# A change to a kernel

A Trainium2 kernel in raw Bass. Each change is traced through the code before it is run; then its result is given, and at the end why.

## The inputs

From the reference program:

~~~python
D_MODEL = 1024
BATCH = 1
SEQ = 512
DEPTH = 1
DEC_BATCH = 8
DEC_SEQ = 4
PAST_LEN = 1024
PAGE_SIZE = 128
HEAD_DIM = 64
FOX_HEADS = 8
DSW_HEADS = 8
FOX_W = FOX_HEADS * HEAD_DIM
DSW_W = DSW_HEADS * HEAD_DIM
DSW_WINDOWS = (128, 512, 2048)
DSW_DILATIONS = (1, 4, 16)
DSW_TAPS = DSW_WINDOWS[0] // DSW_DILATIONS[0] + 1
DSW_MAX_WINDOW = max(DSW_WINDOWS)
FFN_HIDDEN = ((8 * D_MODEL + 3 * 256 - 1) // (3 * 256)) * 256
Q_BLOCK = 128
ROPE_THETA = 10000.0
RMS_EPS = 1e-6
SCALE = HEAD_DIM ** -0.5
FORGET_BIAS_BASE = 2.0
IN_SIZES = (FOX_W, FOX_W, FOX_W, FOX_HEADS, DSW_W, DSW_W, DSW_W, D_MODEL, D_MODEL)
IN_COLS = sum(IN_SIZES)
kernel_name = "fox_dilated_window_hybrid_step"
_drawn_inputs = setup_inputs
def setup_inputs(seed: int = 0) -> dict:
    key = jax.random.key(seed)
    ks = iter(jax.random.split(key, 32))
    f32 = jnp.float32
    def nrm(shape, scale=1.0):
        return scale * jax.random.normal(next(ks), shape, f32)
    n_pages = PAST_LEN // PAGE_SIZE
    n_phys = (5 * DEC_BATCH * n_pages + 3) // 4
    win = min(DSW_MAX_WINDOW, PAST_LEN)
    inp = {}
    inp["x_prompt"] = nrm((BATCH, SEQ, D_MODEL))
    inp["x_sample"] = nrm((DEC_BATCH, DEC_SEQ, D_MODEL))
    inp["cache_k_fox"] = nrm((DEPTH, n_phys, PAGE_SIZE, FOX_HEADS, HEAD_DIM))
    inp["cache_v_fox"] = nrm((DEPTH, n_phys, PAGE_SIZE, FOX_HEADS, HEAD_DIM))
    inp["cache_logf_fox"] = jax.nn.log_sigmoid(
        FORGET_BIAS_BASE + 2.0 * jax.random.uniform(next(ks), (DEPTH, n_phys, PAGE_SIZE, FOX_HEADS), f32)
        + nrm((DEPTH, n_phys, PAGE_SIZE, FOX_HEADS), 0.5))
    inp["state_k_dsw"] = nrm((DEPTH, DEC_BATCH, win, DSW_HEADS, HEAD_DIM))
    inp["state_v_dsw"] = nrm((DEPTH, DEC_BATCH, win, DSW_HEADS, HEAD_DIM))
    inp["page_table"] = jax.random.permutation(next(ks), n_phys)[:DEC_BATCH * n_pages].reshape(
        DEC_BATCH, n_pages).astype(jnp.int32)
    inp["norm1_g"] = 1.0 + nrm((DEPTH, D_MODEL), 0.02)
    inp["w_in"] = nrm((DEPTH, D_MODEL, IN_COLS), D_MODEL ** -0.5)
    inp["b_f"] = FORGET_BIAS_BASE + 2.0 * jax.random.uniform(next(ks), (DEPTH, FOX_HEADS), f32)
    inp["q_norm_fox"] = 1.0 + nrm((DEPTH, HEAD_DIM), 0.02)
    inp["k_norm_fox"] = 1.0 + nrm((DEPTH, HEAD_DIM), 0.02)
    inp["q_norm_dsw"] = 1.0 + nrm((DEPTH, HEAD_DIM), 0.02)
    inp["k_norm_dsw"] = 1.0 + nrm((DEPTH, HEAD_DIM), 0.02)
    inp["w_o_fox"] = nrm((DEPTH, FOX_W, D_MODEL), FOX_W ** -0.5)
    inp["w_o_dsw"] = nrm((DEPTH, DSW_W, D_MODEL), DSW_W ** -0.5)
    inp["w_out"] = nrm((DEPTH, D_MODEL, D_MODEL), D_MODEL ** -0.5)
    inp["norm2_g"] = 1.0 + nrm((DEPTH, D_MODEL), 0.02)
    inp["w_gate"] = nrm((DEPTH, D_MODEL, FFN_HIDDEN), D_MODEL ** -0.5)
    inp["w_up"] = nrm((DEPTH, D_MODEL, FFN_HIDDEN), D_MODEL ** -0.5)
    inp["w_down"] = nrm((DEPTH, FFN_HIDDEN, D_MODEL), FFN_HIDDEN ** -0.5)
    return inp
def setup_inputs(seed=0):
    import zlib
    import numpy as np
    out = dict(_drawn_inputs(seed))
    spreads = {}
    factors = {'cache_logf_fox': 3.939,
     'norm1_g': 2.825,
     'q_norm_fox': 8.0,
     'k_norm_fox': 2.821,
     'q_norm_dsw': 8.0,
     'k_norm_dsw': 3.01,
     'norm2_g': 3.91}
    for name, (base, spread) in spreads.items():
        noise = np.random.default_rng([zlib.crc32(name.encode()), seed]).standard_normal(out[name].shape)
        drawn = base * np.exp(spread * noise) if base else spread * noise
        out[name] = __import__('jax').numpy.asarray(drawn.astype(out[name].dtype))
    for name, factor in factors.items():
        out[name] = (out[name] * factor).astype(out[name].dtype)
    return out
~~~

## The kernel

This version passes the check below. Parts that the changes do not touch are left out, as marked.

~~~python
import concourse.bass as bass
from concourse import mybir
from contextlib import ExitStack
D, TP, DB, DS = 1024, 512, 8, 4
TS = DB * DS
T = TP + TS
HALF = T // 2
KT = D // 128
HD, H = 64, 8
W = H * HD
NPAIR = W // 128
FFN, KF = 2816, 22
PAST, PAGE = 1024, 128
NPG = PAST // PAGE
# ... lines 15 to 18 left out
NCH = [NPG + 1, 6]
NALL = NCH[0] + NCH[1]
NKF = 3
KD = KF // 2
PASSES = ((0, 0), (0, 1), (1, 0))
COL_F, COL_G = 3 * W, 3 * W + H + 3 * W
BLOCKS = [W, 0, 3 * W + H + W, 3 * W + H, 2 * W, 3 * W + H + 2 * W]
C_ID, C_MEAN, C_ONE, C_TRI, C_NTRI, C_LC, C_COS, C_SIN, C_DM, C_FM = 0, 128, 256, 384, 512, 1408, 1920, 2240, 2560, 2584
C_END = 2588
def program(nc, x_prompt, x_sample, cache_k, cache_v, cache_lf, state_k, state_v, page_table, norm1_g, w_in, b_f,
# ... lines 29 to 31 left out
    ALU, ACT, AX = mybir.AluOpType, mybir.ActivationFunctionType, mybir.AxisListType
    ds = bass.ds
    ctx = ExitStack()
    with ctx:
        ctx.enter_context(nc.allow_non_contiguous_dma(reason="small parameter vectors"))
        names = set()
        def sem(name):
            return ctx.enter_context(nc.semaphore(name))
# ... lines 40 to 42 left out
        cur = [0]
# ... lines 44 to 48 left out
        def put(shape, at=None, part=128):
            n = 1
            for s in shape:
                n *= s
            if at is None:
                at = cur[0]
                cur[0] += n + -n % 8
            assert at + n <= ARENA, (at, n)
            count[0] += 1
            return shaped(nc.alloc_sbuf_tensor_at(f"buffer{count[0]}", [part, n], f32, offset=arena_at + 4 * at)[:, :], shape)
        def put_r(name, shape, at):
            n = 1
            for s in shape:
                n *= s
            assert at + n <= ARENA, (at, n)
            t = nc.alloc_sbuf_tensor_at(name, [128, n], mybir.dt.float32r, offset=arena_at + 4 * at)
            return shaped(t[:, :], shape)
        cp = put([C_END + 4])
        ident = cp[:, C_ID:C_ID + 128]
        mean1 = cp[:, C_MEAN:C_MEAN + 128]
        ones = cp[:, C_ONE:C_ONE + 128]
        tri = cp[:, C_TRI:C_TRI + 128]
        ntri = cp[:, C_NTRI:C_NTRI + 896]
        logc = cp[:, C_LC:C_LC + 512]
        cosr = cp[:, C_COS:C_COS + 320].rearrange("p (t d) -> p t d", d=64)
        sinr = cp[:, C_SIN:C_SIN + 320].rearrange("p (t d) -> p t d", d=64)
        dmask = cp[:, C_DM:C_DM + 24].rearrange("p (c q) -> p c q", q=4)
# ... lines 76 to 82 stand in the diff
        g1 = put([KT])
        g2 = put([KT])
        bf = put([H])
        ptab = put([64]).bitcast(i32)
        rstd = put([T])
        ssq = put([5])
        rst = put([5])
# ... lines 90 to 95 stand in the diff
        mx = put([4, 1])
        mx2 = put([4, 1])
        negm = put([4, 1])
        rs = put([4, 1])
        rinv = put([4, 1])
        xT = put([KT, T])
        X2at = cur[0]
        put([2 * KT * T + 96])
        X2f = put_r("x_split", [2 * KT * T + 96], X2at)
        X2 = X2f[:, 0:2 * KT * T].rearrange("p (a k n) -> p a k n", a=2, k=KT)
        Z = cur[0]
        WQ = put([2, 4, W], Z)
        WQs = put_r("wqkv_split", [2, 2, 4, W], Z + 4096)
# ... lines 109 to 124 left out
        AT = put([2, NPAIR, T], Z + 27792)
        WR = put([4, 1024], Z)
        WS = put_r("w_split", [2, 2, 1024], Z + 4096)
        zg = put([16, T], Z + 8192)
        Vf = put([NCH[0], W], Z + 16896)
        Vd = put([NCH[1], W], Z + 21504)
        Kr = put([5, W], Z + 24576)
        Kx = put([4, W], Z + 2048)
        lfp = put([NCH[0], H], Z + 27136)
        cneg = put([NCH[0], H], Z + 27208)
# ... lines 135 to 152 stand in the diff
        bank = [ctx.enter_context(nc.psum_tensor(f"bank{i}", [128, 512], f32)) for i in range(8)]
        def key_slot(ch):
            return ch % NKF if ch < NCH[0] else NKF + ch - NCH[0]
        def key_rows(ch):
# ... lines 157 to 172 left out
        wd_v = w_down[0].rearrange("(k p) n -> p k n", p=128)
# ... lines 174 to 176 left out
        c_in, p_in, id_in, g_in, f_in = sem("consts_in"), sem("params_in"), sem("ident_in"), sem("norm1_g_in"), sem("wf_in")
        x_in = [sem(f"x_in{t}") for t in range(5)]
        xT_ps, xT_sb, xs_ps, xs_ok, xsh_ok = sem("xT_in_psum"), sem("xT_ready"), sem("xsT_in_psum"), sem("xsT_scaled"), sem("xs_hi")
        ss_ok, std_ok, rst_ok, dgx_ok, rb_ps, rb_ok, xn_ok = [sem("n1_" + s) for s in ("summed", "std", "rstd", "rstd_diag", "rstd_bc_psum", "rstd_bc", "xn_ready")]
        fT_ps, fT_ok, wfg_ok, pad_ok, zn_ok = sem("fT_in_psum"), sem("fT_copied"), sem("wf_scaled"), sem("pads_zeroed"), sem("gate_normed")
        sq2_ok, sq2_used, std2_ok, rstd2_ok, u_ok = [sem("n2_" + s) for s in ("squared", "summed", "std", "rstd", "u_ready")]
        z_init, eps_ok = sem("zeroed"), sem("eps_laid")
# ... lines 184 to 190 stand in the diff
        st_k = sem("rows_stored")
        st_lf = sem("logf_stored")
        sts = sem("sample_rows_stored")
        cT_ps, cT_sb, cb_ps, cb_sb, nd_ok = sem("cT_in_psum"), sem("cT_ready"), sem("c_in_psum"), sem("negc_ready"), sem("ndiag_ready")
        Qs_ok = sem("Qs_ready")
        s_ps, s_mx, s_nm, p_ok, pt_ps, pt_a, pt_v, o_ps, r_ok, a_ok, at_ps, at_ok = [sem("pa_" + s) for s in (
            "scores", "max_step", "negmax", "probs", "probsT_psum", "probsT_act", "probsT_dve", "out_psum", "recip",
            "out_rows", "outT_psum", "outT_ready")]
        vf_in, l_in, vd_in = [sem(s) for s in ("vfox_in", "lfox_in", "vdsw_in")]
        k_in = [sem(f"keys_in{s}") for s in range(NKF + NCH[1])]
        w_in_ = [sem(f"w_in{s}") for s in range(4)]
        wh_ok, wl_ok, prod_ps, g_ok = sem("w_hi"), sem("w_lo"), sem("product_halves"), sem("gate_copied")
        cc_ps, cc_ok = sem("sc_in_psum"), sem("sc_ready")
        kt_ps, kt_a, kt_v, ktq = sem("skT_psum"), sem("skT_act"), sem("skT_dve"), sem("skT_used")
# ... lines 205 to 210 stand in the diff
        wd_in = [sem(f"wd_in{s}") for s in range(2)]
        dh_ok, dl_ok = sem("wd_hi"), sem("wd_lo")
        d_ps, y_ok, yt_ps, yst_ok = sem("down_out"), sem("yT_ready"), sem("y_in_psum"), sem("y_rows_ready")
        y_st = [sem(f"y_stored{s}") for s in range(2)]
# ... lines 215 to 217 left out
        def _(sp):
            sp.dma_start(ident, cpack[:, C_ID:C_ID + 128]).then_inc(id_in, 16)
# ... lines 220 to 222 left out
            def shift(b):
                sp.dma_start(kds_v[b, 0:PAST - DS], sk_v[b, DS:PAST]).then_inc(cpy, 16)
                sp.dma_start(vds_v[b, 0:PAST - DS], sv_v[b, DS:PAST]).then_inc(cpy, 16)
            for n in range(12):
                blk, kh = n // 2, n % 2
                if n >= 2:
                    sp.wait_ge(wql_ok, n - 1)
                sp.dma_start(WQ[:, n % 2], win_v[:, 4 * kh:4 * kh + 4, BLOCKS[blk]:BLOCKS[blk] + W]).then_inc(wq_in[n % 2], 16)
# ... lines 231 to 238 left out
            sp.wait_ge(z_init, 9)
            ring = lambda s: WR[:, s].rearrange("p (k n) -> p k n", n=128)
            def pages(b, first):
# ... lines 242 to 244 left out
                sp.dma_start(lfp[0:DS, NPG, :], lfs_v[ds(b, 1)].rearrange("a g n -> (a g) n")).then_inc(l_in, 16)
# ... lines 246 to 259 left out
                for n in range(4):
                    if not first:
                        sp.wait_ge(kt_ps, b * NALL - NCH[1] + n + 1)
# ... lines 263 to 267 left out
                if not first:
                    sp.wait_ge(wl_ok, 2 * b)
# ... lines 270 to 272 left out
                for n in range(NPG):
                    sp.dma_start(Vf[:, n, :], cv_v[ds(page[n], 1)].rearrange("a g n -> (a g) n")).then_inc(vf_in, 16)
                sp.dma_start(Vf[0:DS, NPG, :], vfs_v[ds(b, 1)].rearrange("a g n -> (a g) n")).then_inc(vf_in, 16)
                if not first:
                    sp.wait_ge(so_ps, 2 * b)
                for n in range(4):
                    sp.dma_start(Vd[:, n, :], sv_v[ds(b, 1), 512 + 128 * n:640 + 128 * n].rearrange("a g n -> (a g) n")).then_inc(vd_in, 16)
                sp.dma_start(Vd[:, 4, :], sv_v[ds(b, 1), 0:512].rearrange("a (g r) n -> (a g) r n", r=16)[:, 0:4, :]).then_inc(vd_in, 16)
                sp.dma_start(Vd[0:DS, 5, :], vds_v[ds(b, 1), PAST - DS:PAST].rearrange("a g n -> (a g) n")).then_inc(vd_in, 16)
            pages(0, True)
            with sp.Fori(1, DB) as b:
                pages(b, False)
            for m in range(8):
                if m < 2:
                    sp.wait_ge(wl_ok, 16 + m - 1)
                elif m < 4:
                    sp.wait_ge(kt_ps, DB * NALL)
                else:
                    sp.wait_ge(wl_ok, 16 + m - 3)
# ... lines 292 to 310 stand in the diff
            sp.wait_ge(st_lf, 16)
            sp.wait_ge(sts, 16 * 5)
        @block.gpsimd
        def _(pool):
            nc.gpsimd.memset(epsc, EPS).then_inc(eps_ok, 1)
            nc.gpsimd.memset(Qs, 0.0).then_inc(z_init, 1)
            nc.gpsimd.memset(lfx, 0.0).then_inc(z_init, 1)
            nc.gpsimd.memset(ssum, 1.0).then_inc(z_init, 1)
            nc.gpsimd.memset(ssq, 1.0).then_inc(pad_ok, 1)
            nc.gpsimd.memset(X2f[:, 2 * KT * T:].bitcast(f32), 0.0).then_inc(pad_ok, 1)
            nc.gpsimd.memset(fT[0:8], 0.0).then_inc(pad_ok, 1)
            pool.dma_start(sel[0:8], selin.rearrange("h (a c) -> h a c", c=128)).then_inc(p_in, 16)
            for n, g in enumerate((kn_f, qn_f, kn_d, qn_d)):
# ... lines 324 to 326 left out
            pool.dma_start(g2, norm2_g[0].rearrange("(k p) -> p k", p=128)).then_inc(p_in, 16)
# ... lines 328 to 330 left out
            for blk, out_p, out_s in ((0, kfp_v, kfs_v), (2, kdp_v, kds_v)):
# ... lines 332 to 335 left out
                else:
                    pool.dma_start(out_s[:, PAST - DS:PAST, :], rows[0:TS, blk, 4, :]).then_inc(sts, 16)
            for k, out_p, out_s in ((0, vfp_v, vfs_v), (1, vdp_v, vds_v)):
                pool.wait_ge(z_used, 5 * (4 + k) + 5)
                pool.dma_start(out_p, vrows[:, 0:4, k * W:(k + 1) * W]).then_inc(st_k, 16)
                if k == 0:
                    pool.dma_start(out_s.rearrange("b s n -> (b s) n"), vrows[0:TS, 4, k * W:(k + 1) * W]).then_inc(sts, 16)
                else:
                    pool.dma_start(out_s[:, PAST - DS:PAST, :], vrows[0:TS, 4, k * W:(k + 1) * W]).then_inc(sts, 16)
            pool.wait_ge(tr_a, 8)
            pool.wait_ge(tr_v, 8)
            pool.wait_ge(z_init, 3)
            for k in range(2):
                for j in range(2):
                    nc.gpsimd.tensor_copy(Qs[64 * j:64 * j + 64, k, :, :, j, :],
                                          qkT[64 * j:64 * j + 64, 8 + 4 * k:12 + 4 * k, TP:T].rearrange("p c (b q) -> p b c q", q=DS)).then_inc(Qs_ok, 1)
            pool.wait_ge(Qs_ok, 4)
            for h in range(H):
                pool.wait_ge(cb_sb, h + 1)
                nc.gpsimd.tensor_tensor(ndiag[:, h], negc[:, h].rearrange("p (c n) -> p c n", n=128),
# ... lines 356 to 362 stand in the diff
            nc.gpsimd.memset(key_rows(NALL - 1), 0.0).then_inc(z_init, 1)
            pool.wait_ge(rb_ok, 2)
            for n in range(16):
                pool.wait_ge(g_ok, 2 * n + 2)
                nc.gpsimd.tensor_tensor(zg[:, n, :], zg[:, n, :], rstd, ALU.mult).then_inc(zn_ok, 1)
        @block.scalar
        def _(act):
            def stds(used, ok, dst):
                act.wait_ge(used, KT)
                for hf in range(2):
                    nc.scalar.activation(dst[:, hf * HALF:(hf + 1) * HALF], bank[6 + hf][:, 0:HALF], ACT.Sqrt, bias=epsc).then_inc(ok, 1)
            def hi(dst, src, whole, n, done):
                act.wait_ge(whole, n)
                nc.scalar.copy(dst, src).then_inc(done, 1)
# ... lines 377 to 391 left out
            nc.scalar.activation(ssq, ssq, ACT.Sqrt, bias=epsc, scale=1.0 / D).then_inc(std_ok, 1)
            act.wait_ge(g_in, 16)
            act.wait_ge(xs_ok, 1)
            nc.scalar.copy(X2[:, 0, :, TP:T], xgs).then_inc(xsh_ok, 1)
            for k in range(KT):
                act.wait_ge(xT_ps, k + 1)
                nc.scalar.activation(X2[:, 0, k, 0:TP], bank[k][:, :], ACT.Copy, scale=g1[:, k:k + 1]).then_inc(xh_ok, 1)
# ... lines 399 to 449 left out
            for u in range(0, 16, 2):
# ... lines 451 to 454 left out
                b0 = 2 * (u % 3)
# ... lines 456 to 486 left out
            def w_hi(c, s, first=False, gates=False):
                if isinstance(c, int) and c < 16 or gates:
                    act.wait_ge(w_in_[s], 16 * (c - s) + 32)
                else:
                    act.wait_ge(w_in_[s], 8 * (c - s) - 128 + (256 if s < 2 else 0) + 32)
                if not first:
                    act.wait_ge(prod_ps, 2 * c - 2)
                nc.scalar.copy(WS[:, s % 2, 0], WR[:, s]).then_inc(wh_ok, 1)
            def gate(b, s, hf):
                act.wait_ge(prod_ps, 4 * b + 2 * s + hf + 1)
                act.wait_ge(c_in, 16)
                nc.scalar.copy(zg[:, ds(2 * b + s, 1), hf * HALF:(hf + 1) * HALF].rearrange("p a n -> p (a n)"),
                               bank[6 + hf][:, 0:HALF]).then_inc(g_ok, 1)
            act.wait_ge(z_init, 9)
# ... lines 501 to 503 left out
            def batch(b, first=False, last=False):
# ... lines 505 to 513 left out
                nc.scalar.activation(S1, S1, ACT.Exp).then_inc(sp_ok, 1)
# ... lines 515 to 521 left out
            w_hi(0, 0, True)
# ... lines 523 to 525 left out
            with act.Fori(1, DB - 1) as b:
                batch(b)
            batch(DB - 1, last=True)
            w_hi(17, 1)
            for k in range(2 * NPAIR):
                hi(Ahl[:, 0, k], AT[:, k // NPAIR, k % NPAIR], sat_ok, 4 * DB, ah_ok)
            for m in range(8):
                act.wait_ge(zn_ok, m + 9)
# ... lines 534 to 565 stand in the diff
                if not last:
                    w_hi(c + 3, (2 * s + 3) % 4)
            with act.Fori(0, KF // 2 - 1) as i:
                for s in range(2):
# ... lines 570 to 576 stand in the diff
                if warm:
                    act.wait_ge(y_st[s], 32 * (m // 2) if isinstance(m, int) else 0)
                nc.scalar.copy(yst[:, s, 0:4, :], bank[4 + 2 * s][:, :].rearrange("p (t n) -> p t n", n=128))
                nc.scalar.copy(yst[0:TS, s, 4, :], bank[5 + 2 * s][0:TS, 0:128]).then_inc(yst_ok, 1)
# ... lines 581 to 583 left out
            for m in range(8):
                for n in (2 * m + 2, 2 * m + 3):
                    if n < 16:
                        d_hi(n)
# ... lines 588 to 591 left out
                act.wait_ge(y_st[s], 32 * 4)
        @block.vector
        def _(dve):
            V = nc.vector
# ... lines 596 to 612 stand in the diff
            V.tensor_tensor(xgs, xs_rows, g1.rearrange("p (k e) -> p k e", e=1).to_broadcast([128, KT, TS]), ALU.mult).then_inc(xs_ok, 1)
            V.tensor_copy(xT[:, :, TP:T], xs_rows).then_inc(xs_ok, 1)
            dve.wait_ge(xs_ok, 1)
            lo(X2[:, 1, :, TP:T], xgs, X2[:, 0, :, TP:T], xsh_ok, 1, xn_ok)
            for k in range(KT):
                dve.wait_ge(xh_ok, k + 1)
                V.scalar_tensor_tensor(X2[:, 1, k, 0:TP], bank[k][:, :], g1[:, k:k + 1], X2[:, 0, k, 0:TP].bitcast(f32), ALU.mult, ALU.subtract).then_inc(xn_ok, 1)
            wq_lo = lambda n: lo(WQs[:, n % 2, 1], WQ[:, n % 2], WQs[:, n % 2, 0], wqh_ok, n + 1, wql_ok)
            wq_lo(0)
            dve.wait_ge(std_ok, 1)
            V.reciprocal(rst, ssq).then_inc(rst_ok, 1)
            dve.wait_ge(rst_ok, 1)
            for t in range(5):
                V.tensor_scalar(dgx[:, t, :], ident, rst[:, t:t + 1], None, ALU.mult).then_inc(dgx_ok, 1)
            wq_lo(1)
            dve.wait_ge(f_in, 16)
            V.tensor_tensor(wf, wf, g1.rearrange("p (k e) -> p k e", e=1).to_broadcast([128, KT, H]), ALU.mult).then_inc(wfg_ok, 1)
            def forget_bias():
                dve.wait_ge(f_ps, 1)
                for t in range(5):
                    P = PT_[t]
                    V.scalar_tensor_tensor(lfx[0:P, t, :], bank[5][0:P, t * H:(t + 1) * H], rst[0:P, t:t + 1], bf[0:P], ALU.mult, ALU.add).then_inc(lfx_ok, 1)
                dve.wait_ge(lfx_ok, 5)
                V.scalar_tensor_tensor(lfe, lfx, -1.0, lfx, ALU.mult, ALU.max).then_inc(lfx_ok, 1)
                V.tensor_scalar(lfa, lfx, 0.0, None, ALU.min).then_inc(lf_ok, 1)
            def forget_log():
                dve.wait_ge(lf_ok, 1)
                dve.wait_ge(lfe_ok, 2)
                V.tensor_tensor(lfx, lfa, lfe, ALU.subtract).then_inc(lf_ok, 2)
            dve.wait_ge(c_in, 16)
            dve.wait_ge(p_in, 16 * N_PARAM)
            dve.wait_ge(z_init, 3)
            def norm_block(blk, rope, i0):
                wq_lo(2 * blk + 2)
                for t in range(5):
                    P = PT_[t]
                    dve.wait_ge(zs_ok, 5 * blk + t + 1)
                    V.reduce_sum(ssum[0:P, blk, t, :], sq[0:P, t % 2, 0:W].rearrange("p (h d) -> p h d", d=HD), AX.X).then_inc(zs_sum, 1)
# ... lines 651 to 687 left out
            for u in range(1, 16, 2):
# ... lines 689 to 692 left out
                b0 = 2 * (u % 3)
# ... lines 694 to 697 left out
            def step(p, u, kind, first=False, last=False):
                if not last:
# ... lines 700 to 726 left out
                    V.tensor_scalar(negm[:, e], last_mx[:, e], -1.0, None, ALU.mult).then_inc(s_nm, 1)
# ... lines 728 to 732 left out
                if not (first and u < 2):
                    v = (u - 2) % 8
                    n = 8 * p + u - 2
                    V.reciprocal(rinv[:, v % 4], rs[:, v % 4]).then_inc(r_ok, 1)
# ... lines 737 to 740 left out
                    V.tensor_scalar(Arow[:, (v // 2) % 2, 64 * (v % 2):64 * (v % 2) + 64], bank[4 + v % 2][:, 0:HD], rinv[:, v % 4], None, ALU.mult).then_inc(a_ok, 1)
            for p in range(8):
                for u in range(8):
                    step(p, u, FOX if p < 4 else DSW, first=p == 0)
            for u in range(2):
                step(8, u, DSW, last=True)
# ... lines 747 to 754 stand in the diff
            dve.wait_ge(z_init, 9)
            w_lo(0, 0)
            def keysT(b, ch):
# ... lines 758 to 762 left out
            def batch(b, last=False):
# ... lines 764 to 770 left out
                V.tensor_tensor(hq(S1)[:, part[0]], sc[:, part[0]], cneg.rearrange("p c (h e) -> p c h e", e=1).to_broadcast([128, NCH[0], H, DS]), ALU.add).then_inc(s1_ok, 1)
                V.tensor_tensor(hq(S1)[:, part[1]], sc[:, part[1]], dmask.rearrange("p c (e q) -> p c e q", e=1).to_broadcast([128, NCH[1], H, DS]), ALU.add).then_inc(s1_ok, 1)
                dve.wait_ge(s1_ok, 3 * b + 1)
                V.tensor_tensor(hq(S1)[:, NPG], hq(S1)[:, NPG], fmask.rearrange("p (a q) -> p a q", a=1).to_broadcast([128, H, DS]), ALU.add).then_inc(s1_ok, 1)
                dve.wait_ge(s1_ok, 3 * b + 3)
                for k in range(2):
                    V.reduce_max(mp[:, 32 * k:32 * k + 32], S1[:, part[k]].rearrange("p c n -> p n c"), AX.X).then_inc(mp_ok, 1)
# ... lines 778 to 781 left out
                V.reduce_max(mcol[0:64], bank[5][0:64, 0:128], AX.X).then_inc(m_col, 1)
                dve.wait_ge(m_col, b + 1)
                V.tensor_scalar(dg[0:64], ident[0:64, 0:64], mcol[0:64], None, ALU.mult).then_inc(dg_ok, 1)
                dve.wait_ge(mb_ps, b + 1)
                for k in range(2):
                    V.tensor_tensor(S1[:, part[k]], S1[:, part[k]], bank[5][:, 32 * k:32 * k + 32].rearrange("p (a n) -> p a n", a=1).to_broadcast([128, NCH[k], 32]), ALU.subtract).then_inc(sub_ok, 1)
# ... lines 788 to 801 stand in the diff
                        V.tensor_copy(AT[64 * j:64 * j + 64, k, :, ds(TP + b * DS, DS)], own(k, j)).then_inc(sat_ok, 1)
                keys_next(9)
                w_lo(2 * b + 2, 0)
# ... lines 805 to 809 left out
            with dve.Fori(1, DB - 1) as b:
                batch(b)
            batch(DB - 1, last=True)
            w_lo(17, 1)
            for k in range(2 * NPAIR):
                lo(Ahl[:, 1, k], AT[:, k // NPAIR, k % NPAIR], Ahl[:, 0, k], ah_ok, k + 1, al_ok)
            for m in range(8):
                c0, b0 = 16 + m, 4 * (m % 2)
                dve.wait_ge(prod_ps, 2 * c0 + 2)
                dve.wait_ge(sg_ok, m + 1)
                if m >= 1:
                    dve.wait_ge(mt_ok, m)
                for k in range(2):
                    for hf in range(2):
                        c = slice(hf * HALF, (hf + 1) * HALF)
                        V.tensor_tensor(tg[:, k, c], zg[:, m + 8 * k, c], bank[b0 + 2 * k + hf][:, 0:HALF], ALU.mult).then_inc(tg_ok, 1)
# ... lines 826 to 832 stand in the diff
                    w_lo(26 + m, (26 + m) % 4)
                dve.wait_ge(prod_ps, 2 * (24 + m) + 2)
                for hf in range(2):
# ... lines 836 to 872 stand in the diff
                    if n < 16:
                        d_lo(n)
                dve.wait_ge(d_ps, 2 * m + 2)
                if m >= 2:
                    dve.wait_ge(yt_ps, m - 1)
                for hf in range(2):
                    c = slice(hf * HALF, (hf + 1) * HALF)
                    i = V.tensor_tensor(yT[:, m % 2, c], xT[:, m, c], bank[2 * (m % 2) + hf][:, 0:HALF], ALU.add)
                i.then_inc(y_ok, 1)
        @block.tensor
        def _(pe):
            mm = nc.tensor.matmul
            def halves(banks, w, src, ks, done, first=True, last=True):
                for hf in range(2):
                    for n, (a, b) in enumerate(PASSES):
                        for e, k in enumerate(ks):
                            x = mm(banks[hf][:, 0:HALF], w(a, e), src[:, b, k, hf * HALF:(hf + 1) * HALF],
                                   start=(first and n == 0 and e == 0), stop=(last and n == 2 and e == len(ks) - 1))
                    if done is not None:
                        x.then_inc(done, 1)
                return x
            pe.wait_ge(id_in, 16)
            pe.wait_ge(x_in[4], 16)
            for k in range(KT):
                i = nc.tensor.transpose(bank[7][:, k * TS:(k + 1) * TS], xrow[0:TS, 4, k * 128:(k + 1) * 128], ident[0:TS, 0:TS])
            i.then_inc(xs_ps, 1)
            for t in range(4):
                pe.wait_ge(x_in[t], 16)
                for k in range(KT):
                    if t == 0 and k == 7:
                        pe.wait_ge(xs_ok, 2)
# ... lines 904 to 915 stand in the diff
            def qkv(blk, first):
                for kh in range(2):
                    pe.wait_ge(wql_ok, 2 * blk + kh + 1)
                    for t in range(5):
                        if not first and kh == 0:
                            pe.wait_ge(z_used, 5 * blk + t - 4)
                        if first and kh == 0:
                            pe.wait_ge(xT_sb, t + 1)
                            pe.wait_ge(xn_ok, 5 if t < 4 else KT + 1)
                        for n, (a, b) in enumerate(PASSES):
                            for k in range(4):
                                x = mm(bank[t][:, :], x_tile(a, 4 * kh + k, t), WQs[:, kh, b, k, :],
                                       start=(kh == 0 and n == 0 and k == 0), stop=(kh == 1 and n == 2 and k == 3))
# ... lines 929 to 931 left out
            pe.wait_ge(xT_sb, KT)
# ... lines 933 to 937 left out
            mm(bank[7][:, 0:TS], ones[0:TS], dgx[0:TS, 4, 0:TS], start=True, stop=True).then_inc(rb_ps, 1)
# ... lines 939 to 955 left out
            for u in range(16):
                blk, c = u // 4, u % 4
                b0 = 2 * (u % 3)
# ... lines 959 to 1021 left out
            def keys_T(b, ch, first):
# ... lines 1023 to 1029 left out
                pe.wait_ge(k_in[key_slot(ch)], 16 * (NCH[0] // NKF * b + ch // NKF if ch < NCH[0] else b) + 16)
# ... lines 1031 to 1040 left out
            def gate_wait(b, s, hf, first):
                if hf == 0:
                    pe.wait_ge(wl_ok, 2 * b + s + 1)
                if not (first and s == 0):
                    pe.wait_ge(g_ok, 4 * b + 2 * s + hf - 1)
            def gate(s, n):
                hf, p, k = n // 24, n // 8 % 3, n % 8
                a, b = PASSES[p]
                x = mm(bank[6 + hf][:, 0:HALF], WS[:, s, a, k * 128:(k + 1) * 128], X2[:, b, k, hf * HALF:(hf + 1) * HALF], start=(n % 24 == 0), stop=(n % 24 == 23))
                if n % 24 == 23:
                    x.then_inc(prod_ps, 1)
# ... lines 1052 to 1056 left out
            def sums_of_logf(b, first=False):
# ... lines 1058 to 1060 left out
                mm(bank[5][:, 128:200], ntri[:, 384:512], lfp.rearrange("p c h -> p (c h)"), start=True, stop=False)
                for c in range(NPG):
                    x = mm(bank[5][:, 128 + 8 * (c + 1):200].rearrange("p (c h) -> p c h", h=H), ntri[:, 768:896],
                           lfp[:, c:c + 1, :].to_broadcast([128, NPG - c, H]), start=False, stop=(c == NPG - 1))
                x.then_inc(cc_ps, 1)
            def outputs(b, first):
# ... lines 1067 to 1077 stand in the diff
                    sums_of_logf(b + 1)
                    keys_T(b + 1, 0, False)
                    keys_T(b + 1, 1, False)
                gates(b, 0, 16, first)
                pe.wait_ge(mp_ok, 2 * b + 2)
                nc.tensor.transpose(bank[5][:, 0:128], mp, ident).then_inc(mt_ps, 1)
                gates(b, 16, 24, first)
                pe.wait_ge(dg_ok, b + 1)
                mm(bank[5][:, 0:64], ones[0:64], dg[0:64], start=True, stop=True).then_inc(mb_ps, 1)
                for ch in range(NALL):
# ... lines 1088 to 1092 left out
                        gates(b, 64 + 4 * (ch - 7), 68 + 4 * (ch - 7), first)
                    if not last:
                        x = scores(b + 1, ch)
                    if ch == 6:
# ... lines 1097 to 1104 stand in the diff
                    x.then_inc(sc_ps, 1)
            sums_of_logf(0, True)
            keys_T(0, 0, True)
# ... lines 1108 to 1114 left out
            with pe.Fori(1, DB - 1) as b:
                batch(b)
            batch(DB - 1, last=True)
            pe.wait_ge(sat_ok, 4 * DB)
            pe.wait_ge(g_ok, 4 * DB)
            pe.wait_ge(al_ok, 2 * NPAIR)
            def merged(m, s, first):
                pe.wait_ge(wl_ok, 16 + m + 1)
                if not first:
                    pe.wait_ge(tg_ok, 4 * m - 4)
                for hf in range(2):
                    for k in range(2):
                        for n, (a, b) in enumerate(PASSES):
                            for e in range(NPAIR):
                                x = mm(bank[4 * s + 2 * k + hf][:, 0:HALF], WS[:, s, a, (4 * k + e) * 128:(4 * k + e + 1) * 128],
                                       Ahl[:, b, 4 * k + e, hf * HALF:(hf + 1) * HALF], start=(n == 0 and e == 0), stop=(n == 2 and e == NPAIR - 1))
                    x.then_inc(prod_ps, 1)
            for m in range(2):
                merged(m, m, True)
            with pe.Fori(1, 4) as i:
                for s in range(2):
                    merged(2 * i + s, s, False)
            pe.wait_ge(m_ok, 8)
            ring_w = lambda s: (lambda a, k: WS[:, s, a, k * 128:(k + 1) * 128])
            def out_proj(m, s, first):
# ... lines 1140 to 1161 stand in the diff
            pe.wait_ge(hid_ok, KF)
            def y_out(m):
                pe.wait_ge(y_ok, m + 1)
                if m >= 2:
                    pe.wait_ge(yst_ok, m - 1)
                b0 = 4 + 2 * (m % 2)
                for t in range(4):
                    nc.tensor.transpose(bank[b0][:, t * 128:(t + 1) * 128], yT[:, m % 2, t * 128:(t + 1) * 128], ident)
                nc.tensor.transpose(bank[b0 + 1][0:TS, 0:128], yT[:, m % 2, TP:T], ident).then_inc(yt_ps, 1)
            for m in range(8):
                if m >= 2:
                    pe.wait_ge(y_ok, m - 1)
                for kh in range(2):
                    pe.wait_ge(dl_ok, 2 * m + kh + 1)
                    halves(bank[2 * (m % 2):2 * (m % 2) + 2], lambda a, k: WSD[:, kh, a, k * 128:(k + 1) * 128], Hhl,
                           range(KD * kh, KD * kh + KD), None, first=(kh == 0), last=(kh == 1)).then_inc(d_ps, 1)
# ... lines 1178 to 1205 left out
    for ch in range(6):
# ... lines 1207 to 1235 left out
~~~

## The check

Each version is built for the chip and then run in the instruction-level simulator with its race detector on. The run must end, and the outputs must be finite and agree with the reference within bounds. A version can fail by a data race, a semaphore race, a deadlock, NaN or inf, wrong values, a read of memory that it has not written, or a refusal by the build. The simulator fills memory that was never written with NaN and refuses most reads of bytes that still belong to an earlier tile.

## Change 1, to the kernel above

~~~diff
--- before.py
+++ after.py
@@ -76,7 +76,7 @@
         fmask = cp[:, C_FM:C_FM + 4]
         SEL = cur[0]
         sel = put([H, 128], part=8)
-        onr = put([W], SEL)
+        onr = put([2, 128], SEL)
         WDr = put([2, KD, 128], C_TRI)
         epsc = put([1])
         gains = put([4, HD])
@@ -90,6 +90,7 @@
         ssum = put([4, 5, H])
         lfx = put([5, H])
         lfe = put([5, H])
+        GRat = cur[0]
         lfa = put([5, H])
         negcT = put([TP], part=8)
         Qs = put([2, DB, NPAIR, 2, DS])
@@ -135,18 +136,20 @@
         mp = put([128], Z + 27280)
         mcol = put([1], Z + 27408)
         dg = put([64], Z + 27416)
-        ps_ = put([64], Z + 27480)
-        ri = put([1], Z + 27544)
+        ps_ = put([2, NPAIR, 32], Z + 27480)
+        ri = put([2], Z + 27736)
         KTs = put([3, W], Z + 32144)
         S1 = put([NALL, 32], Z + 33680)
         Ahl = put_r("a_split", [2, 2 * NPAIR, T], Z + 16896)
+        M2 = put_r("m_split", [2, KT, T], Z + 8192)
         tg = put([2, T], Z + 25600)
         sq2 = put([2, T], Z + 26688)
-        std2 = put([T], Z + 32256)
+        std2 = rstd
         tmpM = put([2, T], Z + 32800)
         Hhl = put_r("h_split", [2, KF, T], Z + 8192)
         sg = put([2, T], Z + 32128)
         tmpH = put([T], Z + 33216)
+        gr = put([2, T], GRat)
         WSD = put_r("wd_split", [2, 2, KD * 128], Z)
         yT = put([2, T], X2at)
         yst = put([2, 5, 128], X2at + 1088)
@@ -184,7 +187,7 @@
         f_ps, lfx_ok, lfe_ok, lf_ok = sem("f_in_psum"), sem("f_biased"), sem("f_act"), sem("logf_ready")
         wq_in = [sem(f"wqkv_in{s}") for s in range(2)]
         wqh_ok, wql_ok = sem("wqkv_hi"), sem("wqkv_lo")
-        xh_ok, ut_ok, uh_ok, ah_ok, al_ok = [sem(n) for n in ("xn_hi", "u_whole", "u_hi", "a_hi", "a_lo")]
+        xh_ok, uh_ok, ah_ok, al_ok = [sem(n) for n in ("xn_hi", "u_hi", "a_hi", "a_lo")]
         z_ps, z_used = sem("z_in_psum"), sem("z_copied")
         zs_ok, zs_sum, zs_std, zs_inv, row_s, row_ok = [sem("row_" + s) for s in ("squared", "summed", "std", "inverse", "step", "done")]
         tr_ps, tr_a, tr_v = sem("qkT_in_psum"), sem("qkT_copied_act"), sem("qkT_copied_dve")
@@ -205,6 +208,7 @@
         sc_ps, s1_ok, mp_ok, mt_ps, m_col, dg_ok, mb_ps, sub_ok, sp_ok, sum_ok, so_ps, ri_ok, on_ok, ot_ps, sat_ok = [sem("sa_" + n) for n in (
             "scores", "biased", "chunk_max", "max_T", "max", "max_diag", "max_bc", "shifted", "probs", "sums", "outputs", "recip", "rows", "rows_T", "outT")]
         cpy = sem("state_copied")
+        gr_ok, ub_ok = sem("ffn_gate_normed"), sem("ffn_up_normed")
         sg_ok, tg_ok, mt_ok, mh_ok, m_ok = sem("gates_sigmoid"), sem("merge_step"), sem("m_whole"), sem("m_hi"), sem("m_ready")
         h_ok = sem("h_ready")
         sil_ok, gm_ok, ht_ok, hh_ok, hid_ok = sem("ffn_sigmoid"), sem("ffn_gate_mul"), sem("hidden_whole"), sem("hidden_hi"), sem("hidden_ready")
@@ -292,19 +296,21 @@
                 for k in range(2):
                     sp.dma_start(ring(m % 4)[:, 4 * k:4 * k + 4], wof_v[k][:, :, m * 128:(m + 1) * 128]).then_inc(w_in_[m % 4], 16)
             for m in range(8):
+                if m == 4:
+                    sp.wait_ge(sat_ok, 4 * DB)
+                    for kh in range(2):
+                        sp.dma_start(WDr[:, kh], wd_v[:, KD * kh:KD * kh + KD, 0:128]).then_inc(wd_in[kh], 16)
+                    for b in range(5, DB):
+                        shift(b)
                 sp.wait_ge(wl_ok, 24 + m - 3)
                 sp.dma_start(ring(m % 4), wx_v[:, :, m * 128:(m + 1) * 128]).then_inc(w_in_[m % 4], 32)
             with sp.Fori(0, KF // 2) as i:
                 for s in range(4):
                     sp.wait_ge(wl_ok, 32 + 4 * i + s - 3)
                     sp.dma_start(ring(s), wg_v[s % 2][:, :, ds((2 * i + s // 2) * 128, 128)]).then_inc(w_in_[s], 32)
-            sp.wait_ge(sat_ok, 4 * DB)
-            for b in range(5, DB):
-                shift(b)
-            for n in range(16):
+            for n in range(2, 16):
                 m, kh = n // 2, n % 2
-                if n >= 2:
-                    sp.wait_ge(dl_ok, n - 1)
+                sp.wait_ge(dl_ok, n - 1)
                 sp.dma_start(WDr[:, kh], wd_v[:, KD * kh:KD * kh + KD, m * 128:(m + 1) * 128]).then_inc(wd_in[kh], 16)
             sp.wait_ge(cpy, 16 * 2 * DB)
             sp.wait_ge(st_k, 16 * 4)
@@ -356,7 +362,7 @@
                                         tri.rearrange("p (a n) -> p a n", a=1).to_broadcast([128, 4, 128]), ALU.add).then_inc(nd_ok, 1)
             pool.wait_ge(at_ok, 32)
             nc.gpsimd.memset(mp, 0.0).then_inc(z_init, 1)
-            nc.gpsimd.memset(onr, 0.0).then_inc(z_init, 1)
+            nc.gpsimd.memset(ps_, 1.0).then_inc(z_init, 1)
             for t in (Vf, lfp):
                 nc.gpsimd.memset(t[:, NPG, :], 0.0).then_inc(z_init, 1)
             nc.gpsimd.memset(Vd[:, 5, :], 0.0).then_inc(z_init, 1)
@@ -534,32 +540,33 @@
                 nc.scalar.activation(zg[:, m:m + 9:8, :], zg[:, m:m + 9:8, :], ACT.Sigmoid).then_inc(sg_ok, 1)
             for m in range(8):
                 w_hi(18 + m, (18 + m) % 4)
-                hi(X2[:, 0, m], tmpM[:, m % 2], mt_ok, m + 1, mh_ok)
-            for c in range(26, 34):
-                w_hi(c, c % 4)
+                hi(M2[:, 0, m], tmpM[:, m % 2], mt_ok, m + 1, mh_ok)
             for m in range(8):
+                w_hi(26 + m, (26 + m) % 4)
                 act.wait_ge(h_ok, m + 1)
+                nc.scalar.activation(X2[:, 0, m], xT[:, m], ACT.Copy, scale=g2[:, m:m + 1]).then_inc(uh_ok, 1)
                 if m >= 2:
                     act.wait_ge(sq2_used, m - 1)
                 nc.scalar.activation(sq2[:, m % 2], xT[:, m], ACT.Square).then_inc(sq2_ok, 1)
             stds(sq2_used, std2_ok, std2)
-            for k in range(KT):
-                hi(X2[:, 0, k], tmpM[:, k % 2], ut_ok, k + 1, uh_ok)
             def d_hi(n):
                 s = n % 2
                 act.wait_ge(wd_in[s], 16 * (n // 2) + 16)
                 if n >= 2:
                     act.wait_ge(d_ps, n - 1)
+                elif n == 1:
+                    act.wait_ge(prod_ps, 2 * 75)
                 else:
-                    act.wait_ge(prod_ps, 2 * 76)
+                    act.wait_ge(wl_ok, 75)
                 nc.scalar.copy(WSD[:, s, 0], WDr[:, s].rearrange("p k n -> p (k n)")).then_inc(dh_ok, 1)
             def silu(m, s, last=False):
                 c = 32 + 2 * m
-                act.wait_ge(prod_ps, 2 * c + 2)
-                for hf in range(2):
-                    nc.scalar.activation(sg[:, s, hf * HALF:(hf + 1) * HALF], bank[4 * s + hf][:, 0:HALF], ACT.Sigmoid).then_inc(sil_ok, 1)
+                act.wait_ge(gr_ok, m + 1)
+                nc.scalar.activation(sg[:, s], gr[:, s], ACT.Sigmoid).then_inc(sil_ok, 1)
                 if not last:
                     w_hi(c + 2, (2 * s + 2) % 4)
+                else:
+                    d_hi(0)
                 act.wait_ge(ht_ok, m + 1)
                 act.wait_ge(c_in, 16)
                 nc.scalar.copy(Hhl[:, 0, ds(m, 1)].rearrange("p a n -> p (a n)"), tmpH).then_inc(hh_ok, 1)
@@ -570,7 +577,6 @@
                     silu(2 * i + s, s)
             silu(KF - 2, 0)
             silu(KF - 1, 1, last=True)
-            d_hi(0)
             d_hi(1)
             def yrows(m, s, warm):
                 act.wait_ge(yt_ps, m + 1)
@@ -596,17 +602,6 @@
             def lo(dst, whole, part, done_hi, n, done):
                 dve.wait_ge(done_hi, n)
                 V.tensor_tensor(dst, whole, part.bitcast(f32), ALU.subtract).then_inc(done, 1)
-            def scaled(std, rok, ok, g, src, sdt, tmp, whole_ok, hi_ok):
-                dve.wait_ge(std, 2)
-                V.reciprocal(sdt, sdt).then_inc(rok, 1)
-                dve.wait_ge(rok, 1)
-                for k in range(KT + 1):
-                    if k < KT:
-                        if k >= 2:
-                            dve.wait_ge(ok, k - 1)
-                        V.scalar_tensor_tensor(tmp[:, k % 2], src[:, k], g[:, k:k + 1], sdt, ALU.mult, ALU.mult).then_inc(whole_ok, 1)
-                    if k >= 1:
-                        lo(X2[:, 1, k - 1], tmp[:, (k - 1) % 2], X2[:, 0, k - 1], hi_ok, k, ok)
             dve.wait_ge(g_in, 16)
             dve.wait_ge(xs_ps, 1)
             xs_rows = bank[7][:, 0:KT * TS].rearrange("p (k n) -> p k n", n=TS)
@@ -747,8 +742,7 @@
             hq = lambda a: a.rearrange("p c (h q) -> p c h q", q=DS)
             part = [slice(0, NCH[0]), slice(NCH[0], NALL)]
             def own(k, j):
-                at = 32 * k + DS * j
-                return bank[4][64 * j:64 * j + 64, :].rearrange("p (c x) -> p c x", x=128)[:, :, at:at + DS]
+                return bank[4][64 * j:64 * j + 64, 128 * k:128 * k + 128].rearrange("p (c x) -> p c x", x=32)[:, :, DS * j:DS * j + DS]
             def w_lo(c, s):
                 dve.wait_ge(wh_ok, c + 1)
                 V.tensor_tensor(WS[:, s % 2, 1], WR[:, s], WS[:, s % 2, 0].bitcast(f32), ALU.subtract).then_inc(wl_ok, 1)
@@ -788,14 +782,16 @@
                 keys_next(3)
                 dve.wait_ge(sp_ok, b + 1)
                 for k in range(2):
-                    V.reduce_sum(ps_[:, 32 * k:32 * k + 32], S1[:, part[k]].rearrange("p c n -> p n c"), AX.X).then_inc(sum_ok, 1)
+                    V.reduce_sum(ps_[:, k, :, 0:8], S1[:, part[k]].rearrange("p c (a n) -> p a n c", n=8), AX.X).then_inc(sum_ok, 1)
                 keys_next(5)
                 w_lo(2 * b + 1, 1)
                 keys_next(7)
                 dve.wait_ge(so_ps, 2 * b + 2)
-                V.reciprocal(ri[0:64], bank[5][0:64, 0:1]).then_inc(ri_ok, 1)
+                V.reciprocal(ri, bank[5][:, 0:2]).then_inc(ri_ok, 1)
                 dve.wait_ge(ri_ok, b + 1)
-                V.tensor_scalar(onr[0:64], bank[4][0:64, :], ri[0:64], None, ALU.mult).then_inc(on_ok, 1)
+                for k in range(2):
+                    i = V.tensor_scalar(onr[:, k, :], bank[4][:, 128 * k:128 * k + 128], ri[:, k:k + 1], None, ALU.mult)
+                i.then_inc(on_ok, 1)
                 dve.wait_ge(ot_ps, b + 1)
                 for k in range(2):
                     for j in range(2):
@@ -826,7 +822,7 @@
                 w_lo(18 + m, (18 + m) % 4)
                 dve.wait_ge(tg_ok, 4 * m + 4)
                 V.tensor_tensor(tmpM[:, m % 2], tg[:, 0], tg[:, 1], ALU.add).then_inc(mt_ok, 1)
-                lo(X2[:, 1, m], tmpM[:, m % 2], X2[:, 0, m], mh_ok, m + 1, m_ok)
+                lo(M2[:, 1, m], tmpM[:, m % 2], M2[:, 0, m], mh_ok, m + 1, m_ok)
             for m in range(8):
                 b0 = 2 * (m % 2)
                 if m < 6:
@@ -836,37 +832,46 @@
                     c = slice(hf * HALF, (hf + 1) * HALF)
                     i = V.tensor_tensor(xT[:, m, c], xT[:, m, c], bank[b0 + hf][:, 0:HALF], ALU.add)
                 i.then_inc(h_ok, 1)
+                dve.wait_ge(uh_ok, m + 1)
+                V.scalar_tensor_tensor(X2[:, 1, m], xT[:, m], g2[:, m:m + 1], X2[:, 0, m].bitcast(f32), ALU.mult, ALU.subtract).then_inc(u_ok, 1)
             w_lo(32, 0)
             w_lo(33, 1)
-            dve.wait_ge(h_ok, KT)
-            scaled(std2_ok, rstd2_ok, u_ok, g2, xT, std2, tmpM, ut_ok, uh_ok)
+            dve.wait_ge(std2_ok, 2)
+            V.reciprocal(std2, std2).then_inc(rstd2_ok, 1)
+            dve.wait_ge(rstd2_ok, 1)
             def hidden(m, s, last=False):
                 b0, c0 = 4 * s, 32 + 2 * m
-                dve.wait_ge(sil_ok, 2 * m + 2)
+                dve.wait_ge(prod_ps, 2 * c0 + 2)
                 for hf in range(2):
                     c = slice(hf * HALF, (hf + 1) * HALF)
-                    V.tensor_tensor(sg[:, s, c], sg[:, s, c], bank[b0 + hf][:, 0:HALF], ALU.mult).then_inc(gm_ok, 1)
+                    i = V.tensor_tensor(gr[:, s, c], std2[:, c], bank[b0 + hf][:, 0:HALF], ALU.mult)
+                i.then_inc(gr_ok, 1)
                 if not last:
                     w_lo(c0 + 2, (2 * s + 2) % 4)
-                dve.wait_ge(gm_ok, 2 * m + 2)
+                dve.wait_ge(sil_ok, m + 1)
+                V.tensor_tensor(gr[:, s], gr[:, s], sg[:, s], ALU.mult).then_inc(gm_ok, 1)
                 dve.wait_ge(prod_ps, 2 * c0 + 4)
                 for hf in range(2):
                     c = slice(hf * HALF, (hf + 1) * HALF)
-                    i = V.tensor_tensor(tmpH[:, c], sg[:, s, c], bank[b0 + 2 + hf][:, 0:HALF], ALU.mult)
-                i.then_inc(ht_ok, 1)
+                    i = V.tensor_tensor(tmpH[:, c], std2[:, c], bank[b0 + 2 + hf][:, 0:HALF], ALU.mult)
+                i.then_inc(ub_ok, 1)
+                dve.wait_ge(gm_ok, m + 1)
+                dve.wait_ge(ub_ok, m + 1)
+                V.tensor_tensor(tmpH, tmpH, gr[:, s], ALU.mult).then_inc(ht_ok, 1)
                 dve.wait_ge(hh_ok, m + 1)
                 V.tensor_tensor(Hhl[:, 1, ds(m, 1)].rearrange("p a n -> p (a n)"), tmpH,
                                 Hhl[:, 0, ds(m, 1)].rearrange("p a n -> p (a n)").bitcast(f32), ALU.subtract).then_inc(hid_ok, 1)
                 dve.wait_ge(hid_ok, m + 1)
                 if not last:
                     w_lo(c0 + 3, (2 * s + 3) % 4)
+                else:
+                    d_lo(0)
+            d_lo = lambda n: lo(WSD[:, n % 2, 1], WDr[:, n % 2].rearrange("p k n -> p (k n)"), WSD[:, n % 2, 0], dh_ok, n + 1, dl_ok)
             with dve.Fori(0, KF // 2 - 1) as i:
                 for s in range(2):
                     hidden(2 * i + s, s)
             hidden(KF - 2, 0)
             hidden(KF - 1, 1, last=True)
-            d_lo = lambda n: lo(WSD[:, n % 2, 1], WDr[:, n % 2].rearrange("p k n -> p (k n)"), WSD[:, n % 2, 0], dh_ok, n + 1, dl_ok)
-            d_lo(0)
             d_lo(1)
             for m in range(8):
                 for n in (2 * m + 2, 2 * m + 3):
@@ -904,12 +909,6 @@
                     i = nc.tensor.transpose(bank[k][:, t * 128:(t + 1) * 128], xrow[:, t, k * 128:(k + 1) * 128], ident)
                     if t == 3:
                         i.then_inc(xT_ps, 1)
-            def mean_square(ok, used, src):
-                for k in range(KT):
-                    pe.wait_ge(ok, k + 1)
-                    for hf in range(2):
-                        i = mm(bank[6 + hf][:, 0:HALF], mean1, src[:, k % 2, hf * HALF:(hf + 1) * HALF], start=(k == 0), stop=(k == KT - 1))
-                    i.then_inc(used, 1)
             def x_tile(a, k, t):
                 at = (a * KT + k) * T + t * 128
                 return X2f[:, at:at + 128]
@@ -1067,11 +1066,14 @@
                 pe.wait_ge(sum_ok, 2 * b + 2)
                 if not first:
                     pe.wait_ge(sat_ok, 4 * b)
-                mm(bank[5][0:64, 0:1], ps_, ones[:, 0:1], start=True, stop=True)
+                for k in range(2):
+                    mm(bank[5][:, k:k + 1], ps_[:, k].rearrange("p c n -> p (c n)"), ones[:, 0:1], start=True, stop=True)
                 for k in range(2):
                     pe.wait_ge((vf_in, vd_in)[k], 16 * NCH[k] * (b + 1))
                     for ch in range(NCH[k]):
-                        x = mm(bank[4][32 * k:32 * k + 32, :], S1[:, ch + k * NCH[0]], (Vf, Vd)[k][:, ch, :], start=(ch == 0), stop=(ch == NCH[k] - 1))
+                        for c in range(NPAIR):
+                            x = mm(bank[4][32 * c:32 * c + 8, 128 * k:128 * k + 128], S1[:, ch + k * NCH[0], 8 * c:8 * c + 8],
+                                   (Vf, Vd)[k][:, ch, 128 * c:128 * c + 128], start=(ch == 0), stop=(ch == NCH[k] - 1))
                     x.then_inc(so_ps, 1)
             def batch(b, first=False, last=False):
                 if not last:
@@ -1097,8 +1099,8 @@
                         outputs(b, first)
                         gates(b, 38, 52, first)
                         pe.wait_ge(on_ok, b + 1)
-                        for c in range(NPAIR):
-                            x = nc.tensor.transpose(bank[4][:, c * 120:c * 120 + 128], onr[:, c * 128:(c + 1) * 128], ident)
+                        for k in range(2):
+                            x = nc.tensor.transpose(bank[4][:, k * 128:(k + 1) * 128], onr[:, k, :], ident)
                         x.then_inc(ot_ps, 1)
                         gates(b, 52, 64, first)
                 if not last:
@@ -1140,22 +1142,40 @@
                 pe.wait_ge(wl_ok, 24 + m + 1)
                 if not first:
                     pe.wait_ge(h_ok, m - 1)
-                halves(bank[2 * s:2 * s + 2], ring_w(s), X2, range(KT), prod_ps)
-            for m in range(2):
-                out_proj(m, m, True)
-            with pe.Fori(1, 4) as i:
-                for s in range(2):
-                    out_proj(2 * i + s, s, False)
-            mean_square(sq2_ok, sq2_used, sq2)
-            pe.wait_ge(u_ok, KT)
+                halves(bank[2 * s:2 * s + 2], ring_w(s), M2, range(KT), prod_ps)
+            def up_first(k0, k1):
+                for k in range(k0, k1):
+                    pe.wait_ge(u_ok, k + 1)
+                    for hf in range(2):
+                        for n, (a, b) in enumerate(PASSES):
+                            x = mm(bank[hf][:, 0:HALF], WS[:, 0, a, k * 128:(k + 1) * 128], X2[:, b, k, hf * HALF:(hf + 1) * HALF],
+                                   start=(k == 0 and n == 0), stop=(k == KT - 1 and n == 2))
+                        if k == KT - 1:
+                            x.then_inc(prod_ps, 1)
+            def mean_of(k):
+                pe.wait_ge(sq2_ok, k + 1)
+                for hf in range(2):
+                    i = mm(bank[6 + hf][:, 0:HALF], mean1, sq2[:, k % 2, hf * HALF:(hf + 1) * HALF], start=(k == 0), stop=(k == KT - 1))
+                i.then_inc(sq2_used, 1)
+            for m in range(8):
+                out_proj(m, m % 2, m < 2)
+                if m >= 2:
+                    mean_of(m - 2)
+            for k in range(6, 8):
+                if k == 7:
+                    up_first(0, 7)
+                mean_of(k)
             def up(m, s, first):
                 if not first:
                     pe.wait_ge(ht_ok, m - 1)
                 for k in range(2):
                     pe.wait_ge(wl_ok, 32 + 2 * m + k + 1)
                     halves(bank[4 * s + 2 * k:4 * s + 2 * k + 2], ring_w(k), X2, range(KT), prod_ps)
-            for m in range(2):
-                up(m, m, True)
+            up_first(7, 8)
+            pe.wait_ge(wl_ok, 32 + 2)
+            halves(bank[2:4], ring_w(1), X2, range(KT), prod_ps)
+            pe.wait_ge(std2_ok, 2)
+            up(1, 1, True)
             with pe.Fori(1, KF // 2) as i:
                 for s in range(2):
                     up(2 * i + s, s, False)
~~~

### Trace

1. Hunks, in order.
- `onr` becomes `[2, 128]` over SEL. `GRat` marks the address of `lfa`.
- `ps_` becomes `[2, 4, 32]`, `ri` becomes 2 wide at Z+27736, `M2` is laid at Z+8192, `std2 = rstd`, and `gr` is laid at `GRat`.
- `ut_ok` goes; `gr_ok` and `ub_ok` arrive.
- Sync: the first two `WDr` loads and the shifts move to m == 4 of the out-projection weight loop.
- Pool: the memset of `onr` becomes one of `ps_` to 1.0.
- ACT: merged hi goes to `M2`; `w_hi(26 + m)` is interleaved with h; X2 hi is taken straight from `xT`; `d_hi` waits and `silu` change.
- DVE: `scaled` goes; `own`, the sums, `ri` and `onr` are reshaped; X2 lo moves into the h loop; `hidden` applies `std2`.
- PE: `mean_square` goes; the sample outputs use four quadrants of bank 4; `out_proj` is unrolled; `up_first` and `mean_of` are added.

2. Do the sample outputs index correctly? For pair c the stationary is `S1[:, ..., 8c:8c+8]` (heads 2c and 2c+1) and the moving operand is V columns 128c to 128c+127. Row 32c+4j+q is the result. The transpose puts it at bank 4, partition 64j+d, column 128k+32c+4j+q, and `own` takes x = 4j..4j+3 of each 32. That matches. Output partitions 0, 32, 64 and 96 are legal column tiles.
The PSUM page of the Trainium skill says a start flag clears bits per bank and written quadrant, not data. The four c groups are in separate quadrants, and k = 1 starts after k = 0 is complete, so its sums survive.

3. Rows 32c+8 to 32c+31 of bank 4 are now read by `bank[4][:, 128 * k:128 * k + 128]` without being written here. Can they be NaN? The opening transposes filled all 128 partitions and 512 columns of bank 4 with x, so stale values exist. Their `ri` comes from `ps_` columns memset to 1.0, which gives 1/128. The identity transpose carries finite junk only to columns `own` skips.
`z_init` still totals 9. `ri` ends at Z+27738, below `AT` at Z+27792; the earlier-phase buffers at those offsets are in left-out lines.

4. Does `M2` clobber `zg`? Both are 16 × 544 floats from Z+8192, so `M2[:, 0, m]` is `zg[m]` and `M2[:, 1, m]` is `zg[m + 8]`. Both are read into `tg` at step m, before `mt_ok` reaches m+1, and `hi` waits for that value. Closed.

5. `gr` takes 1088 floats: `lfa` 40, `negcT` 512, `Qs` 512, then `mx`, `mx2`, `negm` at 8 each, exactly 1088. All are attention data, dead by the FFN. `rstd` is last read by Pool's `zg` scaling; ACT waited for `zn_ok` up to 16 before `stds`, so reuse is ordered.

6. `WDr` spans floats 384 to 3200: tri through fmask, then `onr` at 2592. The early load follows `sp.wait_ge(sat_ok, 4 * DB)`, which comes after the last `ot_ps`, so `onr` and the masks are finished with. `wd_in` still gets 16 for n = 0 and 1, and the later loop starts at 2.

7. Late `d_hi(0)`: WSD floats 0 to 1407 are WR slots 0 and 1 (c = 72, 73), and `wl_ok >= 75` means those splits are complete. `d_lo(0)` reaches into slot 2 (c = 74), also split. `d_hi(1)` waits `prod_ps` 150, so unit 74 has left WS slot 0. Ordered.

8. Can the interleaved out-projection deadlock? m = 0: `w_hi(26)` needs `prod_ps` 50, given by `out_proj(0)`; DVE then does `w_lo(26)`, h, and waits `uh_ok` 1. m = 2: ACT needs `sq2_used` 1 from `mean_of(0)`, after `out_proj(2)`, which needs `wl_ok` 27 and `h_ok` 1. m = 7: `out_proj(7)` needs `wl_ok` 32, from `w_lo(31)` in DVE's m = 5 trip; `w_hi(33)` needs `prod_ps` 64 from `out_proj(7)`. No cycle.

9. Banks for `up_first`: banks 0 and 1 last held `out_proj(6)`. The preceding `mean_of(6)` waits `sq2_ok` 7, which follows `h_ok` 7, so DVE has read them. Ordered.

10. Weights for `up_first`: it reads `WS[:, 0, a, ...]` with a = 0, 0, 1 from `PASSES`. That is unit 32: hi from ACT's `w_hi(32)`, lo from DVE's `w_lo(32, 0)`. Which wait covers each?
The only wait inside is `pe.wait_ge(u_ok, k + 1)`, at most 7 in `up_first(0, 7)`. Hi: ACT issues `w_hi(32)` at m = 6 before its square for `sq2_ok` 7, and ACT is strict FIFO, so hi is covered.
Lo: DVE calls `w_lo(26 + m)` only for m < 6, units 26 to 31. `w_lo(32, 0)` stands after the whole m loop, behind the operation that makes `u_ok` 8.

11. Does an earlier PE wait cover it? The strongest on `wl_ok` is `out_proj(7)`'s `wl_ok >= 24 + 7 + 1 = 32`, while `w_lo(32)` makes the count 33. `mean_of(6)` waits `sq2_ok` 7, an ACT count that follows `h_ok` 7, which DVE makes before `w_lo(32)`. The old path waited `wl_ok` 33 in `up(0, 0, True)`; the new explicit `pe.wait_ge(wl_ok, 32 + 2)` comes only after `up_first(7, 8)`.

12. In the other direction, `w_lo(32)` waits only `wh_ok` 33. Nothing holds it until PE has finished reading, or holds PE until it has written. PE's third pass for k = 0 to 6 therefore reads `WS[:, 0, 1]` unordered with DVE's write of the same bytes; read first, it gets the lo of unit 30. Even k = 7 has only `u_ok` 8, which precedes `w_lo(32)`.

13. Remaining places: `up(1, 1, True)` overwrites banks 6 and 7 after `std2_ok` 2, so ACT's square roots have read them. In `hidden`, `gr` and `tmpH` products wait `sil_ok`, `gm_ok` and `ub_ok` at m+1. Neither adds a fault.

14. Forecast: the missing `wl_ok` 33 wait leaves an unordered write and read of `WS[:, 0, 1]` on every schedule, and the race detector should report it before outputs are compared. Stale low halves would also cost accuracy, but that comes later. No build refusal or deadlock was found ahead of it.

Verdict before the run: it fails with a data race (chance of passing: 4 in 100).

### Result

The version failed with a data race.

~~~text
RaceCondition: Single-core race (core 0)
WRITE(w_split_96) without proper synchronization with prior op READ(w_split_96) which is PE instruction #4410, but this WRITE is only synchronized with PE instructions through #4400.
Prior Instruction I-6799 :  PE Matmult out=[dt.float32@bank1_set:[[512, 128], [1, 272]]] in=[dt.float32r@x_split_75_set+272:[[8800, 128], [1, 272]], dt.float32r@w_split_96_set+1024:[[4096, 128], [1, 128]]] start_tensor_calc=False stop_tensor_calc=False tile_size=(128, 128) tile_position=(0, 0) 
Current Instruction I-3358 : DVE TensorTensor wait:S[w_hi]>=33 out=[dt.float32r@w_split_96_set+1024:[[4096, 128], [1, 1024]]] in=[dt.float32@buffer45_95_set:[[4096, 128], [1, 1024]], dt.float32@w_split_96_set:[[4096, 128], [1, 1024]]] op=AluOpType.subtract  update:S[w_lo]++1
~~~

## Trying a fix

Steps 10 to 12 found this: DVE I-3358, `w_lo(32, 0)`, writes `w_split`+1024, unordered with PE #4410, the k = 0 third pass into bank1. PE needs `wl_ok` 33. Splitting unit 32 at m = 6 lets that wait keep the early start.

~~~diff
--- before.py
+++ after.py
@@ -826,5 +826,5 @@
             for m in range(8):
                 b0 = 2 * (m % 2)
-                if m < 6:
+                if m < 7:
                     w_lo(26 + m, (26 + m) % 4)
                 dve.wait_ge(prod_ps, 2 * (24 + m) + 2)
@@ -835,5 +835,4 @@
                 dve.wait_ge(uh_ok, m + 1)
                 V.scalar_tensor_tensor(X2[:, 1, m], xT[:, m], g2[:, m:m + 1], X2[:, 0, m].bitcast(f32), ALU.mult, ALU.subtract).then_inc(u_ok, 1)
-            w_lo(32, 0)
             w_lo(33, 1)
             dve.wait_ge(std2_ok, 2)
@@ -1145,4 +1144,5 @@
                 halves(bank[2 * s:2 * s + 2], ring_w(s), M2, range(KT), prod_ps)
             def up_first(k0, k1):
+                pe.wait_ge(wl_ok, 32 + 1)
                 for k in range(k0, k1):
                     pe.wait_ge(u_ok, k + 1)
~~~

The wait orders every read of unit 32 after its split, and `wh_ok` 33 already orders the split after `out_proj(6)`. The order of units and the total of `wl_ok` stay the same. The new risk is a deadlock at m = 6, but `w_hi(32)` needs only `out_proj(6)`, whose waits are `wl_ok` 31 and `h_ok` 5, both met earlier. A hidden fault in the later FFN steps is the main doubt. Chance of passing: 88 in 100.

The patched version passed the check.

The run confirms that the patched version is free of the reported race; it was not run on a chip. The patch cures the fault. In it DVE's m = 6 addition stands behind the split, and the two passes that read the high half of the weights stand behind the new wait too. A wait before the third pass alone is another place. The forecast's "`w_hi(32)` needs only `out_proj(6)`" is false: it also waits on `w_in_[s]`. No run tested the move alone.

## Why change 1 failed

A read on one engine of bytes that another engine writes needs a wait that is met only once that write is done, on the write's own count or on one ordered after it; in change 1 every count of `u_ok` belongs to a DVE operation issued before the write. The rule comes from the message, and the Trainium skill's big-picture page agrees that engines are ordered only through semaphores. Before the change, `up(0, 0, True)` held the wait. A chip would be harmed too (not run): PE could multiply by a stale or partly written low half.

The trace in hindsight. The forecast was right. Steps 10, 11 and 12 decided it: the list of units behind the read, the earlier wait that falls one short, and the pair that the message prints. Steps 3 and 5 rested partly on left-out lines for earlier uses of those offsets. The patched version passes with one wait added and one split moved from after the loop into its m = 6 trip, so the doubts on `M2`, `gr`, `WDr`, the sample quadrants and the unrolled loop are settled for the simulator. The trace named no second fault.

To carry over. When a change moves reads out of the routine that held their waits, check that each wait they relied on, here `wl_ok` for the low half of the weights, or another wait that orders the same write, still stands before the moved reads.
